# A change to a kernel

A Trainium2 kernel in raw Bass. Each change is traced through the code before it is run; then its result is given, and at the end why.

## The inputs

From the reference program:

~~~python
D_MODEL = 1024
BATCH = 1
SEQ = 256
DEPTH = 2
CHUNK = 64
Q_BLOCK = 128
N_MIXERS = 2
DIFF_HEADS = 8
DIFF_HEAD_DIM = D_MODEL // (2 * DIFF_HEADS)
SB_HEADS = 16
SB_HEAD_DIM = D_MODEL // SB_HEADS
N_GROUPS = 4
EXPERTS_PER_GROUP = 8
N_EXPERTS = N_GROUPS * EXPERTS_PER_GROUP
TOP_K = 2
EXPERT_HIDDEN = D_MODEL // 2
MOE_BLOCK = 128
RMS_EPS = 1e-6
SUBLN_EPS = 1e-5
CTX_LEN = 256
GRID_W = 64
F_GROUPS = 4
F_GROUP_DIM = D_MODEL // 16
F_WIDTH = F_GROUPS * F_GROUP_DIM
G_HEADS = 4
G_HEAD_DIM = D_MODEL // 16
G_WIDTH = G_HEADS * G_HEAD_DIM
CHUNK_2 = 128
A_HEADS = 8
A_NOPE = D_MODEL // 16
A_ROPE = D_MODEL // 32
A_V = D_MODEL // 16
A_QK = A_NOPE + A_ROPE
A_WIDTH = A_HEADS * A_V
Q_LORA = D_MODEL // 4
KV_LORA = D_MODEL // 8
MIX_WIDTH = F_WIDTH + G_WIDTH + A_WIDTH
IN_WIDTH = 2 * F_WIDTH + 3 * G_WIDTH + Q_LORA + KV_LORA + A_ROPE + A_WIDTH
ROPE_BASE = 10000.0
EPS = 1e-6
_drawn_inputs = setup_inputs
def setup_inputs(seed=0):
    out = dict(first_inputs(seed))
    for name, value in second_inputs(seed + 1).items():
        if name != "x":
            out[name + "_2"] = value
    return out
def setup_inputs(seed=0):
    import zlib
    import numpy as np
    out = dict(_drawn_inputs(seed))
    spreads = {}
    factors = {'norm1_g': 4.693,
     'norm2_g': 3.53,
     'diff_lambda_k1': 8.0,
     'diff_lambda_q2': 8.0,
     'diff_subln_g': 5.337,
     'router_group_b': 7.454,
     'router_expert_b': 5.4,
     'final_norm_g': 2.733,
     'ctx_2': 6.105,
     'b_mod_2': 6.091,
     'norm_g_2': 7.726,
     'g_ln_g_2': 8.0,
     'g_bs_2': 8.0,
     'q_a_g_2': 8.0,
     'w_uq_2': 2.834,
     'kv_a_g_2': 8.0,
     'q_norm_g_2': 8.0,
     'k_norm_g_2': 8.0}
    for name, (base, spread) in spreads.items():
        noise = np.random.default_rng([zlib.crc32(name.encode()), seed]).standard_normal(out[name].shape)
        drawn = base * np.exp(spread * noise) if base else spread * noise
        out[name] = __import__('jax').numpy.asarray(drawn.astype(out[name].dtype))
    for name, factor in factors.items():
        out[name] = (out[name] * factor).astype(out[name].dtype)
    return out
~~~

## The kernel

This version passes the check below. Parts that the changes do not touch are left out, as marked.

~~~python
from collections import namedtuple
from contextlib import ExitStack
import concourse.bass as bass
import numpy as np
from concourse import mybir
F32 = mybir.dt.float32
I32 = mybir.dt.int32
ALU = mybir.AluOpType
ACT = mybir.ActivationFunctionType
AX = mybir.AxisListType
P = 128
D = 1024
S = 256
TT = S // P
KT = D // P
HEADS_D = 8
HEADS_S = 16
HD = 64
NG, NE = 4, 8
NX = NG * NE
FH = 512
FK = FH // P
RING = 6
KEPT = 1
SLOT = KT * 512
NBIG = -1e30
A_HEADS, A_QK, A_NOPE, A_ROPE, A_V = 8, 96, 64, 32, 64
IN_W = 2208
WORK = 19140
SLOTS = 64
# ... lines 31 to 36 stand in the diff
            selw=QUAD, selT=2, scat=QUAD - 1, acc=TT, sel=NQ, logits=1, memb=1, rank_mm=1, gdiff=1, ediff=1, r_exp=2, picks=1)
COUNT = {n: (4, 4, 2, 4) for n in ("u_mm", "tok", "u_ss", "u_rms", "u_n", "u_tr", "uT")}
COUNT.update({n: (16, 16, 0, 16) for n in ("a_s", "a_max", "a_exp", "a_n", "a_tr", "a_pT")})
COUNT.update({n: (8, 8, 0, 8) for n in ("a_pv", "a_o")})
COUNT.update({n: (1, 1, 0, 1) for n in ("v_ss", "v_rms", "v_n", "wsT", "fa_mm", "fa", "ft_mm", "ft", "fm_mm", "f_out", "sg_mm",
                                        "g_out")})
COUNT.update({n: (1, 1, 1, 1) for n in ("c_ss", "c_rms", "c_mm", "cT")})
COUNT.update({n: (2, 2, 2, 2) for n in ("rms2", "h2", "c_n")})
COUNT.update({"h2T_mm": (4, 4, 4, 4), "h2T": (4, 8, 4, 8)})
COUNT.update({n: (10, 10, 2, 10) for n in ("in_mm", "proj")})
# ... lines 47 to 53 stand in the diff
CONST2_W = sum(w for _, w in CONST2_COLS)
def constants():
    i, j = np.arange(P)[:, None], np.arange(P)[None, :]
    k = np.arange(S)[None, :]
    def dist(q, k):
# ... lines 59 to 67 stand in the diff
    inv = (np.float32(10000.0) ** (-np.arange(0, half, 2, dtype=np.float32) / np.float32(half))).astype(np.float32)
    ar, ac = (pos // 64).astype(np.float32)[:, None] * inv, (pos % 64).astype(np.float32)[:, None] * inv
    ang = np.concatenate([ar, ar, ac, ac], 1)
    sign = np.repeat([-1.0, 1.0, -1.0, 1.0], A_ROPE // 4)
    tok = lambda a: np.asarray(a).reshape(TT, P, -1).transpose(1, 0, 2).reshape(P, -1)
    th = 2 * np.pi * ((pos[:, None] * pos[None, :]) % S) / S
    f = np.arange(HD)
    tf = 2 * np.pi * ((f[:, None] * f[None, :]) % HD) / HD
    scale = 1.0 / np.sqrt(S * HD)
    two = np.eye(2)
    second = np.concatenate([tok(np.cos(ang)), tok(np.sin(ang) * sign), tok(np.cos(th)), tok(np.sin(th)),
                             np.kron(two, np.cos(tf)) * scale, -np.kron(two, np.sin(tf)) * scale], 1)
    return {"consts": first.astype(np.float32), "consts2": second.astype(np.float32)}
class Chain:
    def __init__(self, eng, sem):
        self.eng, self.sem, self.n = eng, sem, 0
    def __call__(self, ins):
        self.n += 1
        ins.then_inc(self.sem, 1)
        self.eng.wait_ge(self.sem, self.n)
def build(nc, a, out):
    ctx = ExitStack()
    sb = lambda name, shape, dt=F32: ctx.enter_context(nc.sbuf_tensor(name, shape, dt))
    sems = {}
    def sem(name):
        if name not in sems:
            sems[name] = ctx.enter_context(nc.semaphore(name))
        return sems[name]
    with ctx:
        program(nc, a, out, sb, sem, ctx)
def program(nc, a, out, sb, sem, ctx):
    ring = sb("ring", [P, RING, SLOT])
    cst = sb("cst", [P, CONST_W])
    x = sb("x", [P, TT, D])
    rows = sb("rows", [P, 5, D])
    work = sb("work", [P, WORK])
# ... lines 104 to 109 stand in the diff
    modf = mod.rearrange("r (o n) -> o (r n)", o=1)
    expert_rows = nc.dram_tensor("expert_rows", ((NX - QUAD) * LIST, D), F32, kind="Internal").ap()
    C, at = {}, 0
    for name, w in CONST_COLS:
        C[name] = cst[:, at:at + w]
        at += w
    ident = C["ident"]
    hide = cst[:, 7 * P + SLOTS:10 * P + SLOTS]
    class Carver:
        def __init__(self, start=0):
            self.at = start
        def __call__(self, *shape):
            n = int(np.prod(shape))
            v = work[:, self.at:self.at + n]
            self.at += n
            assert self.at <= WORK, self.at
            names = "abcd"[:len(shape)]
# ... lines 127 to 131 left out
    base = carve.at
    line = rows[:, 4, 512:1024]
    r_w = work[:, WORK - 324:WORK - 36].rearrange("p (t n) -> p t n", t=KT)
    r_b = work[:, WORK - 36:WORK]
# ... lines 136 to 185 left out
    HS_W = QUAD * LIST + SLOTS - LIST
    hS = carve(4 * D)[:, 0:2 * KT * HS_W].rearrange("p (b t n) -> p b t n", b=2, t=KT)
    sel = carve(2, TT, QUAD, LIST)
    carve(2 * TT * QUAD * (SLOTS - LIST))
# ... lines 190 to 193 left out
    outb = carve(2, FH)
    gate2 = rows[:, 4, 0:FH]
# ... lines 196 to 198 left out
    TAIL = NX - QUAD
    ACC = (1, 3, 4, 7)
    GATHER = (3, 1)
    selw = [t_.rearrange("p (e t k n) -> p e t k n", e=QUAD, t=TT, k=2) for t_ in (work[:, 4416:5440], rows[:, 2, :])]
    selT = work[:, hS_at:hS_at + 1024].rearrange("p (e t q) -> p e t q", e=QUAD, t=TT)
# ... lines 204 to 212 left out
    assert carve.at <= WORK - 324
    class Cut:
        def __init__(self):
            self.at = 0
        def __call__(self, *shape):
            n = int(np.prod(shape))
# ... lines 219 to 227 left out
    g4, g4b, g4c, og, eg = (cut(TT, NG) for _ in range(5))
    e32, e32b, memb, spot, fits, share2 = (cut(TT, NX) for _ in range(6))
    hot = cut(2, TT, NX)
    e8, e8b, o1, o2, t8 = (cut(TT, NE) for _ in range(5))
# ... lines 232 to 249 left out
    def down_done(eng, l, e):
        down = expert_item(l, e, 2)
        eng.wait_ge(*((sem("early_used"), EARLY[0] * l + e + 1) if e < EARLY[l] else (free(down), turn_of(down) + 1)))
    SPLIT_AT = 7
    SPLIT = expert_item(1, SPLIT_AT, 0)
    def gu_bank(l, e):
        return bank[0 if l or e >= TAIL else e % 2]
    def down_bank(l, e):
        return 5 + (0 if l and e < TAIL else e % 2)
    def slot(n):
        return n % RING if n < SPLIT else (n - SPLIT) % (RING - KEPT)
    def turn_of(n):
        return sum(slot(m) == slot(n) for m in range(n))
    def loaded(eng, n):
        eng.wait_ge(sem(f"loaded{slot(n)}"), 16 * (turn_of(n) + (slot(n) >= 4)))
    def free(n):
        return sem(f"used{slot(n)}")
    def wslot(n, rows_, cols):
        return ring[:, slot(n), :].rearrange("p (t n) -> p t n", t=rows_)[:, :, 0:cols] if cols else None
    def first_in(t):
        return ring[:, t // 2, t % 2 * 2048:(t % 2 + 1) * 2048]
    def wdown(n):
        return ring[:, slot(n), :].rearrange("p (t n) -> p t n", t=FK)
    OVER_BANKS = (1, 3, 4, 6)
    TURN = ((4, 5, 6, 3), (4, 5, 6, 0))
    def pair_half(n0, t, half):
        lo, hi = sorted((slot(n0), slot(n0 + 1)))
        c = t * 512 + half * S
# ... lines 278 to 282 left out
    class Cut2:
        def __init__(self, first, count):
            self.room, self.at = ring[:, first:first + count, :].rearrange("p r n -> p (r n)"), 0
        def __call__(self, *shape):
            n = int(np.prod(shape))
# ... lines 288 to 292 left out
    cut2 = Cut2(RING - KEPT, KEPT)
    ROPE_W = 2 * TT * A_ROPE
    cst2 = cut2(CONST2_W - ROPE_W)
    w_uq, w_ukv = cut2(2, 768), cut2(1024)
    assert cut2.at <= KEPT * SLOT
    wsT = cst[:, P:5 * P].rearrange("p (h q) -> p h q", h=4)
    gains, at = [], 7 * P + SLOTS
    for w in (256, P, A_QK, A_QK, HD, ROPE_W):
        gains.append(cst[:, at:at + w])
        at += w
    qa_g, kva_g, qn_g, kn_g, ln_g, rope = gains
    assert at <= 13 * P + SLOTS
    mix_y = rows[:, 3, :].rearrange("p (c s) -> p c s", c=4)
    v_y = work[:, rt_free:rt_free + 1024].rearrange("p (t h e) -> p t h e", t=TT, h=A_HEADS)
    cut2 = Cut2(2, RING - KEPT - 2)
# ... lines 308 to 312 left out
    assert cut2.at <= (RING - KEPT - 2) * SLOT
# ... lines 314 to 352 left out
    for name, w in CONST2_COLS:
        C2[name] = rope[:, at:at + w] if at < ROPE_W else cst2[:, at - ROPE_W:at - ROPE_W + w]
# ... lines 355 to 395 left out
    def section(p, s_):
        w = SECTIONS[s_][1]
        at_ = WEIGHTS2.index((p, s_)) % 2 if p else slot(y0_item(ORDER[0].index(s_)))
# ... lines 399 to 410 left out
    def y0_step(front, attention, e, half):
        j = 2 * (e - Y0_STEP0) + half - 1
# ... lines 413 to 424 left out
    def small_weights(eng, l, name):
        put = lambda dst, src, s_: eng.dma_start(dst, src).then_inc(sem(s_), 16)
        mix_weights(eng, 3 * l, name)
        put(w_uq, a["w_uq_2"][l].rearrange("(c p) n -> p c n", p=P), name)
        put(w_ukv, a["w_ukv_2"][l], name)
        put(bsr, a["g_bs_2"][l], name)
        for t_, src in ((qa_g, "q_a_g_2"), (kva_g, "kv_a_g_2"), (qn_g, "q_norm_g_2"), (kn_g, "k_norm_g_2"),
                         (ln_g, "g_ln_g_2")):
            put(t_, a[src][l:l + 1, :].to_broadcast((P, a[src].shape[1])), name)
    def small_in(eng, p):
        eng.wait_ge(*((sem("small_in"), 192), (sem("small_x"), 32), (sem("pool_weights"), 128 + 160))[min(p, 2)])
# ... lines 436 to 438 left out
    def sp_second(sp):
        last = expert_item(1, NX - 1, 2)
        sp.wait_ge(free(last), turn_of(last) + 1)
# ... lines 442 to 471 left out
    def pool_second(pool):
# ... lines 473 to 482 left out
        small_weights(pool, 1, "pool_weights")
# ... lines 484 to 557 left out
    def take_fill(act, link, copy, p, n, b):
# ... lines 559 to 562 left out
        half = w // 2
# ... lines 564 to 566 left out
        elif s_ in ("f", "gq"):
            lo = s_ == "gq"
            link(nc.scalar.activation(dst[:, i, c0:c0 + half], src[:, 0:half], ACT.Silu if lo else ACT.Copy))
            ins = nc.scalar.activation(dst[:, i, c0 + half:c0 + w], src[:, half:w], ACT.Copy if lo else ACT.Silu)
# ... lines 571 to 574 left out
        V = nc.vector
# ... lines 576 to 596 left out
    def c_norm(dve, link, p):
        V = nc.vector
        s = p % 2
        small_in(dve, p)
# ... lines 601 to 617 left out
        V = nc.vector
# ... lines 619 to 632 left out
    def v_norm(dve, link, p):
        V = nc.vector
        g_, _, r_ = v_views(p)
        small_in(dve, p)
# ... lines 637 to 767 left out
        V = nc.vector
# ... lines 769 to 845 left out
        V = nc.vector
# ... lines 847 to 912 left out
    def pe_steps(pe, mm):
        T = nc.tensor
        def turn_c(p):
# ... lines 916 to 925 left out
            small_in(pe, p)
# ... lines 927 to 1115 left out
    def _(sp):
        def room(n):
            if n >= RING:
                sp.wait_ge(free(n), turn_of(n))
        def weight(l, n):
# ... lines 1121 to 1128 left out
            sp.dma_start(wslot(L_BASE[l] + n, KT, 512), src).then_inc(sem(f"loaded{slot(L_BASE[l] + n)}"), 16)
# ... lines 1130 to 1138 left out
        def early(l, n):
            if n != M_BASE[l] + RING:
                return
            sp.wait_ge(sem("ada_used"), KT * (LAST0, LAST1)[l])
            for e in range(EARLY[l]):
                w = a["expert_w_down"][l, e].rearrange("(t p) n -> p t n", p=P)
# ... lines 1145 to 1149 left out
        def pieces(l, e, n0, pair):
# ... lines 1151 to 1153 left out
            for q in range(count):
                for j, name in enumerate(pair):
                    w = a[name][l, e].rearrange("(p t) n -> p t n", p=P)
                    ts = slice(KT // count * q, KT // count * (q + 1))
                    done = sem(f"loaded{slot(n0 + j)}") if q == count - 1 else sem(f"first_in{gate_at + q}")
                    sp.dma_start(wslot(n0 + j, KT, 512)[:, ts, :], w[:, ts, :]).then_inc(done, 16)
            room(n0 + 2)
            w = a["expert_w_down"][l, e].rearrange("(t p) n -> p t n", p=P)
            for q in range(2):
                done = sem(f"loaded{slot(n0 + 2)}") if q else sem(f"first_in{(7, 5)[e - NX + 2]}")
                sp.dma_start(wdown(n0 + 2)[:, 2 * q:2 * q + 2, :], w[:, 2 * q:2 * q + 2, :]).then_inc(done, 16)
        def expert(l, e):
            if l and e in Y0_AT:
# ... lines 1167 to 1169 left out
                sp.dma_start(section(0, s_), w_in_part(0, s_)).then_inc(sem(f"loaded{slot(n)}"), 16)
            n0 = expert_item(l, e, 0)
            pair = ("expert_w_gate", "expert_w_up") if slot(n0) < slot(n0 + 1) else ("expert_w_up", "expert_w_gate")
# ... lines 1173 to 1175 left out
            for j, name in enumerate(pair):
                early(l, n0 + j)
                room(n0 + j)
                sp.dma_start(wslot(n0 + j, KT, 512), a[name][l, e].rearrange("(p t) n -> p t n", p=P)).then_inc(
                    sem(f"loaded{slot(n0 + j)}"), 16)
# ... lines 1181 to 1184 left out
            sp.dma_start(wdown(n0 + 2), a["expert_w_down"][l, e].rearrange("(t p) n -> p t n", p=P)).then_inc(
                sem(f"loaded{slot(n0 + 2)}"), 16)
        def overflow(l):
            last = expert_item(l, TAIL - 1, 2)
            for n in range(last - RING + l * KEPT + 1, last + 1):
                sp.wait_ge(free(n), turn_of(n) + 1)
            for e in range(NX):
# ... lines 1192 to 1195 left out
                sp.dma_start(wdown(2), a["expert_w_down"][l, e].rearrange("(t p) n -> p t n", p=P)).then_inc(sem(f"over_in{l}"), 16)
            sp.wait_ge(sem(f"over_pe{l}"), 5 * NOVER * NX)
        for l in range(2):
# ... lines 1199 to 1202 left out
            for e in range(NX):
                if e == TAIL:
                    sp.wait_ge(sem("cnt"), EACH["cnt"] * l + 1)
                    fullest = sp.value_load(most[0:1, 0:1], min_val=0, max_val=S)
                    with sp.If(fullest > LIST):
# ... lines 1208 to 1211 left out
    def _(pool):
# ... lines 1213 to 1237 left out
        def norm_load(n):
            l, half = n // 2, n % 2
            r = 6 * l + 3 * half
            pool.wait_ge(sem("h_done"), TT * n)
            for dst, src in zip(col_set[n], (mod[r + 1:r + 2, :], mod[r:r + 1, :], a["norm2_g" if half else "norm1_g"][l:l + 1, :])):
                pool.dma_start(dst, src.rearrange("a (p t) -> p (a t)", p=P)).then_inc(sem("norm_in"), 16)
        def gate2_load(l):
            if l:
                pool.wait_ge(sem("out_ev"), NX * l)
            r = 6 * l + 5
            for k in range(2):
                pool.dma_start(gate2[k * SLOTS:(k + 1) * SLOTS, :], mod[r:r + 1, k * FH:(k + 1) * FH].to_broadcast(
                    (SLOTS, FH))).then_inc(sem("gate2_in"), 16)
        def router_load(l):
            pool.dma_start(r_w[:, :, 0:NG], a["router_group_w"][l].rearrange("(p t) n -> p t n", t=KT)).then_inc(sem("pool_weights"), 16)
            pool.dma_start(r_w[:, :, NG:], a["router_expert_w"][l].rearrange("(p t) n -> p t n", t=KT)).then_inc(sem("pool_weights"), 16)
# ... lines 1254 to 1259 stand in the diff
        for k, name in enumerate(("diff_lambda_q1", "diff_lambda_k1", "diff_lambda_q2", "diff_lambda_k2")):
            pool.dma_start(lqk[:, k, :], a[name][0:1, :].to_broadcast((P, HD))).then_inc(sem("lam_in"), 16)
        pool.dma_start(sub_col, a["diff_subln_g"][0:1, :].rearrange("a p -> p a")).then_inc(sem("lam_in"), 16)
        pool.wait_ge(sem("first_mm"), 1)
        ada_bias(1)
        for l in range(2):
            for i in range(8 * LAST0) if l == 0 else range(8 * LAST0 + 3, 8 * LAST1):
                ada_load(i)
                g = i // 8
                if g > LAST0 * l and i % 8 == 2:
                    ada_store(g)
                if g > LAST0 * l and i % 8 == 4:
                    stored(g)
                    ada_bias(g + 1)
                    if g in (1, 5):
                        row_load(2, mod[6 * l + 2:6 * l + 3, :].to_broadcast((P, D)), "gate1_in")
                    if g in (2, 6):
                        norm_load(2 * l + 1)
                        gate2_load(l)
                if i == 2:
                    router_load(0)
                if i == 8 * LAST0 + 6:
                    pool.wait_ge(sem("logits"), 1)
                    router_load(1)
            if l == 0:
                ada_store(LAST0)
                stored(LAST0)
                norm_load(2)
                ada_bias(LAST0 + 1)
            else:
                pool.wait_ge(sem("x_done"), 3)
# ... lines 1291 to 1305 stand in the diff
                pool.wait_ge(sem("a_s"), every("a_s", 0))
            for t in range(TT):
                for k in range(2):
                    pool.indirect_dma_start(
                        y_rows[l][k][:, t, :], None, expert_rows,
                        bass.IndirectOffsetOnAxis(ap=picks[:, 2 * t + k:2 * t + k + 1], axis=0)).then_inc(sem(f"y_rows{t}"), 16)
            if l == 0:
                for i in range(8 * LAST0, 8 * LAST0 + 3):
                    ada_load(i)
            else:
                pool.wait_ge(sem("v_ss"), 1)
                norm_rows(pool, 1)
        stored(LAST1)
        pool_second(pool)
    def stick_act(act, link, copy):
        act.preload_act_table_set("natural_log_exp_and_others")
        for k in range(HEADS_S + 2):
# ... lines 1323 to 1339 left out
    def _(act):
        link = Chain(act, sem("act_step"))
# ... lines 1342 to 1365 left out
        def take_qkv(l):
            for i in range(12):
                act.wait_ge(sem("qkv_mm"), EACH["qkv_mm"] * l + i + 1)
# ... lines 1369 to 1390 left out
            copy(o[:, u % 2, (u // 2) * P:(u // 2 + 1) * P], pv)
            c = 64 + u % 2 * HEADS_D + u // 2
            nc.scalar.activation(o_sq[:, u % 8, :], pv, ACT.Square, accum_out=small[:, c:c + 1]).then_inc(sem("a_o"), 1)
        def sub_root():
            act.wait_ge(sem("a_o"), 16)
            link(nc.scalar.activation(small[:, 80:96], small[:, 64:80], ACT.Ln, scale=1.0 / P, bias=small[:, 41:42]))
            nc.scalar.activation(small[:, 80:96], small[:, 80:96], ACT.Exp, scale=-0.5).then_inc(sem("sub_rms"), 1)
        def take_oT(l):
            for j in range(4):
                act.wait_ge(sem("oT_mm"), j + 1)
                nc.scalar.activation(oT[:, 2 * j:2 * j + 2, :], bank[j][:].rearrange("p (t s) -> p t s", t=2), ACT.Copy,
                                     scale=sub_col).then_inc(sem("oT"), 1)
        def take_gathered(l, c, b):
            act.wait_ge(sem("gat_mm"), EACH["gat_mm"] * l + c + 1)
            gain, shift, _ = col_set[2 * l + 1]
            for k in range(2):
                t = 2 * (c % QUAD) + k
# ... lines 1408 to 1418 stand in the diff
                act.wait_ge(o_pe, 5 * step + 1)
                copy(o_selT.rearrange("p t n -> p (t n)"), bank[2][:, 0:S]).then_inc(o_act_done, 1)
                gain, shift, _ = col_set[2 * l + 1]
                for t in range(KT):
                    ins = nc.scalar.activation(o_h[:, t, :], bank[4][:, t * SLOTS:(t + 1) * SLOTS], ACT.Identity,
                                               scale=gain[:, t:t + 1], bias=shift[:, t:t + 1])
                ins.then_inc(o_act_done, 1)
                act.wait_ge(o_pe, 5 * step + 2)
                nc.scalar.activation(o_act, bank[0][:, 0:S], ACT.Silu).then_inc(o_act_done, 1)
                act.wait_ge(o_pe, 5 * step + 3)
                copy(o_hidT.rearrange("p j n -> p (j n)"), bank[2][:, 0:S]).then_inc(o_act_done, 1)
        def experts(l):
            front, attention = act_steps(act, link, copy)[4:]
            act.preload_act_table(ACT.Silu)
            for c in range(QUAD):
                take_gathered(l, c, 3 + c)
# ... lines 1435 to 1441 stand in the diff
                        overflow(l)
                    for j in range(2):
                        act.wait_ge(sem("selT_mm"), EACH["selT"] * l + j + 1)
                        copy(selT[:, 2 * j:2 * j + 2].rearrange("p e t q -> p (e t q)"), bank[(4, 7)[j]]).then_inc(sem("selT"), 1)
                if l and e in (2, 3):
                    take_turned(act, copy, 0, range(4 * e - 8, 4 * e - 4), Y0_BANKS)
                if l and e in Y0_AT:
                    k = Y0_AT.index(e)
                    for i in range(TT):
                        take_fill(act, link, copy, 0, TT * k + i, Y0_BANKS[i])
                    act.sem_inc(free(y0_item(k)), 1)
                if l:
                    y0_step(front, attention, e, 0)
                    if y0_roots(e):
                        act.preload_act_table(ACT.Silu)
                act.wait_ge(sem("gu"), EACH["gu"] * l + e + 1)
                act.sem_inc(free(n0), 1)
                act.sem_inc(free(n0 + 1), 1)
                nc.scalar.activation(s_act, gu_bank(l, e)[:, 0:S], ACT.Silu).then_inc(sem("silu"), 1)
                act.wait_ge(sem("hid_tr"), EACH["hid_tr"] * l + e + 1)
# ... lines 1462 to 1469 stand in the diff
                if l:
                    y0_step(front, attention, e, 1)
            act.preload_act_table(ACT.Sqrt)
        act.wait_ge(sem("cond_in"), 48)
        nc.scalar.activation(cond, cond, ACT.Silu).then_inc(sem("cond"), 1)
        for l in range(2):
            square_norm(2 * l)
            take_hT(2 * l)
            take_qkv(l)
            if l == 0:
                act.preload_act_table_set("natural_log_exp_and_others")
                act.wait_ge(sem("lam_dot"), 1)
                nc.scalar.activation(lvec[:, 2:4], lvec[:, 0:2], ACT.Exp).then_inc(sem("lam_exp"), 1)
                for k in range(16 + 4):
                    if k < 16:
                        diff_exp(k)
                    if 3 <= k < 19:
                        diff_awT(k - 3)
                    if k >= 4:
                        diff_out(k - 4)
                sub_root()
                take_oT(l)
            else:
                stick_act(act, link, copy)
            square_norm(2 * l + 1)
            scale_rows(2 * l + 1)
            if l:
                for t in range(TT):
                    stream_rms(act, link, 0, t)
            act.wait_ge(sem("gdiff"), EACH["gdiff"] * l + 1)
            nc.scalar.activation(eg, g4c, ACT.Exp).then_inc(sem("r_exp"), 1)
            act.wait_ge(sem("ediff"), EACH["ediff"] * l + 1)
            nc.scalar.activation(ex, den, ACT.Exp).then_inc(sem("r_exp"), 1)
            experts(l)
        square_norm(4)
        act_second(act, link, copy)
    @block.vector
    def _(dve):
        link = Chain(dve, sem("dve_step"))
        V = nc.vector
        def ada_take(g):
# ... lines 1511 to 1532 left out
        def first_norm():
# ... lines 1534 to 1536 left out
            dve.wait_ge(free(3), 1)
# ... lines 1538 to 1546 left out
        def router_prep(l):
            gain, shift, _ = col_set[2 * l + 1]
            of_chunk = lambda c_: c_.unsqueeze(2).to_broadcast((P, KT, NG + NX))
            part = kT.rearrange("p a b -> p (a b)")[:, 0:KT * (NG + NX)].rearrange("p (t n) -> p t n", t=KT)
# ... lines 1551 to 1553 left out
            V.tensor_reduce(kT[:, 2, 0:NG + NX], part.rearrange("p t n -> p n t"), AX.X, ALU.add).then_inc(sem("r_bias"), 1)
            link(V.tensor_tensor(r_w, r_w, of_chunk(gain), ALU.mult))
            dve.wait_ge(sem("r_bias"), 2 * l + 2)
            link(V.tensor_tensor(r_b, r_b, bank[5][:, 0:NG + NX], ALU.add))
        def update_x(n, name, scr):
            gate = rows[:, 2, :]
            dve.wait_ge(sem("gate1_in"), 16 * (n // 2 + 1))
            for i in range(4):
                t, hf = i // 2, i % 2
                dve.wait_ge(sem(name), EACH[name] * (n // 2) + i + 1)
# ... lines 1564 to 1574 left out
        def diff_scores(u):
# ... lines 1576 to 1579 left out
            dist = C["dist1" if qt else "dist0"].unsqueeze(1).to_broadcast((P, 2, nk))
# ... lines 1581 to 1597 left out
        def router(l):
            bc = lambda t, n_: t.unsqueeze(2).to_broadcast((P, TT, n_))
            dve.wait_ge(sem("pool_weights"), 64 * (l + 1))
            dve.wait_ge(sem("logits"), EACH["logits"] * l + 1)
            link(V.memset(hS[:, :, :, QUAD * LIST:], 0.0))
            logits = bank[1][:, 0:TT * (NG + NX)].rearrange("p (t n) -> p t n", t=TT)
            lg, le = logits[:, :, 0:NG], logits[:, :, NG:]
            for t in range(TT):
                link(V.scalar_tensor_tensor(g4[:, t], lg[:, t], rstd[:, t:t + 1], r_b[:, 0:NG], ALU.mult, ALU.add))
                link(V.scalar_tensor_tensor(e32[:, t], le[:, t], rstd[:, t:t + 1], r_b[:, NG:], ALU.mult, ALU.add))
# ... lines 1608 to 1613 left out
            first_max(og, g4, gm, g4b, C["prio4"], NG)
            V.tensor_tensor(g4c, g4, bc(gm, NG), ALU.subtract).then_inc(sem("gdiff"), 1)
            e4 = e32.rearrange("p t (g e) -> p t g e", g=NG)
            e4b = e32b.rearrange("p t (g e) -> p t g e", g=NG)
            for t in range(TT):
                link(V.tensor_tensor(e4b[:, t], e4[:, t], og[:, t].unsqueeze(2).to_broadcast((P, NG, NE)), ALU.mult))
            link(V.tensor_reduce(e8, e32b.rearrange("p t (g e) -> p t e g", g=NG), AX.X, ALU.add))
            first_max(o1, e8, m1, t8, C["prio8"], NE)
            link(V.scalar_tensor_tensor(e8b, o1, -3e38, e8, ALU.mult, ALU.add))
            first_max(o2, e8b, m2, t8, C["prio8"], NE)
            V.tensor_tensor(den, m2, m1, ALU.subtract).then_inc(sem("ediff"), 1)
            for k, o_ in enumerate((o1, o2)):
                link(V.tensor_tensor(hot[:, k].rearrange("p t (g e) -> p t g e", g=NG),
                                     o_.unsqueeze(2).to_broadcast((P, TT, NG, NE)),
                                     og.unsqueeze(3).to_broadcast((P, TT, NG, NE)), ALU.mult))
            V.tensor_tensor(memb, hot[:, 0], hot[:, 1], ALU.add).then_inc(sem("memb"), 1)
            dve.wait_ge(sem("r_exp"), EACH["r_exp"] * l + 2)
# ... lines 1631 to 1635 left out
            dve.wait_ge(sem("rank_mm"), EACH["rank_mm"] * l + 1)
            rank = bank[2][:, 0:TT * NX].rearrange("p (t e) -> p t e", t=TT)
            link(V.scalar_tensor_tensor(place, memb, -2.0 * S, rank, ALU.mult, ALU.add))
            for q in range(2):
                pick(l, q)
            link(V.tensor_reduce(small[0:1, 304:305], bank[2][0:1, TT * NX:TT * NX + NX], AX.X, ALU.max))
            V.tensor_copy(most[0:1, 0:1], small[0:1, 304:305]).then_inc(sem("cnt"), 1)
            link(V.scalar_tensor_tensor(spot, rank, LIST - 1.0, C["ebase"].unsqueeze(1).to_broadcast((P, TT, NX)), ALU.min, ALU.add))
            link(V.tensor_scalar(fits, rank, LIST - 0.5, None, ALU.is_lt))
            link(V.memset(spot[:, :, TAIL:], 0.0))
            link(V.memset(fits[:, :, TAIL:], 0.0))
            for k, part in enumerate((share, share2)):
                link(V.tensor_tensor(part, hot[:, k], w12[:, k, :].unsqueeze(2).to_broadcast((P, TT, NX)), ALU.mult))
            link(V.tensor_tensor(share, share, share2, ALU.add))
            for k in range(2):
                link(V.tensor_tensor(share2, hot[:, k], fits, ALU.mult))
                link(V.tensor_reduce(kept[:, k, :], share2, AX.X, ALU.add))
# ... lines 1653 to 1658 stand in the diff
                            place[:, :, QUAD * q:QUAD * q + QUAD].unsqueeze(3).to_broadcast((P, TT, QUAD, LIST)),
                            ALU.is_equal).then_inc(sem("sel"), 1)
        def choose_tail(l, i):
            e = TAIL + i
            if i == 0:
                link(V.memset(selw[l], 0.0))
            w_ = selw[l][:, i, :, :, 0:LIST]
            link(V.tensor_tensor(w_, C["iota"][:, 0:LIST].unsqueeze(1).unsqueeze(1).to_broadcast((P, TT, 2, LIST)),
                                 place[:, :, e:e + 1].unsqueeze(3).to_broadcast((P, TT, 2, LIST)), ALU.is_equal))
            V.tensor_tensor(w_, w_, share[:, :, e:e + 1].unsqueeze(3).to_broadcast((P, TT, 2, LIST)), ALU.mult).then_inc(
                sem("selw"), 1)
        def add_rows(l, t):
            dve.wait_ge(sem(f"y_rows{t}"), 32 * (l + 1))
            for k, w_ in enumerate((w1, w2)):
                link(V.scalar_tensor_tensor(x[:, t, :], y_rows[l][k][:, t, :], w_[:, t:t + 1], x[:, t, :], ALU.mult, ALU.add))
        def combine(l):
            n = 2 * l + 1
            if l == 0:
                gain_cols(n + 1)
            for t in range(TT):
                dve.wait_ge(sem("acc"), EACH["acc"] * l + t + 1)
                link(V.tensor_tensor(x[:, t, 0:FH], x[:, t, 0:FH], bank[ACC[2 * t]], ALU.add))
                V.tensor_tensor(x[:, t, FH:], x[:, t, FH:], bank[ACC[2 * t + 1]], ALU.add).then_inc(
# ... lines 1682 to 1686 left out
        def overflow(l):
            at = cst[:, 5 * P:7 * P + SLOTS]
            o_pe, o_act_done, o_dve = (sem(f"over_{n_}{l}") for n_ in ("pe", "act", "dve"))
            for step in range(NX * NOVER):
                e, j = step // NOVER, step % NOVER
                V.tensor_tensor(o_sel, at[:, LIST + j * SLOTS:LIST + (j + 1) * SLOTS].unsqueeze(1).unsqueeze(1).to_broadcast(
                    (P, TT, 2, SLOTS)), place[:, :, e:e + 1].unsqueeze(3).to_broadcast((P, TT, 2, SLOTS)),
# ... lines 1694 to 1699 left out
                for i, b in enumerate(OVER_BANKS):
                    t, k = i // 2, i % 2
                    x_ = x[:, t, k * FH:(k + 1) * FH]
# ... lines 1703 to 1705 left out
        def experts(l):
            front, attention = dve_steps(dve, link)[2:]
            dve.wait_ge(sem("gate2_in"), 32 * (l + 1))
            for e in range(NX):
# ... lines 1710 to 1713 left out
                dve.wait_ge(sem("silu"), EACH["silu"] * l + e + 1)
                V.tensor_tensor(hid, s_act, gu_bank(l, e)[:, S:2 * S], ALU.mult).then_inc(sem("hid"), 1)
                q = e // QUAD
                if e % QUAD == 1 and q + 2 < NQ:
                    dve.wait_ge(sem("gat_mm"), EACH["gat_mm"] * l + QUAD * (q + 1))
                    pick(l, q + 2)
                if l and e < TT:
                    if e == 0:
                        gain2(dve, link, 0)
                    stream_scale(dve, link, 0, e)
                    stream_shift(0, e)
                if l and e == Y0_AT[-1]:
                    c_squares(dve, link, 0)
                    v_squares(dve, link, 0)
                if l and e == Y0_STEP0:
                    v_norm(dve, link, 0)
                if l:
                    y0_step(front, attention, e, 1)
                if TAIL - QUAD <= e < TAIL:
                    choose_tail(l, e - TAIL + QUAD)
                if e >= NX - TT:
                    add_rows(l, e - NX + TT)
                down_done(dve, l, e)
# ... lines 1737 to 1743 stand in the diff
                    fullest = dve.value_load(most[0:1, 0:1], min_val=0, max_val=S)
                    with dve.If(fullest > LIST):
                        overflow(l)
        link(V.memset(line, 0.0))
        V.memset(bank[7], 0.0).then_inc(sem("line_zero"), 1)
        link(V.memset(small[:, 40:41], 1e-6))
        V.memset(small[:, 41:42], 1e-5).then_inc(sem("eps"), 1)
        dve.wait_ge(sem("cond"), 1)
        first_norm()
        for l in range(2):
            for g in SUMMED[2 * l:2 * l + 2]:
                ada_sum(g)
                ada_take(g)
            if l == 0:
                dve.wait_ge(sem("lam_in"), 16 * 5)
                link(V.tensor_tensor(lqk[:, 0:4:2, :], lqk[:, 0:4:2, :], lqk[:, 1:4:2, :], ALU.mult))
                V.tensor_reduce(lvec[:, 0:2], lqk[:, 0:4:2, :], AX.X, ALU.add).then_inc(sem("lam_dot"), 1)
# ... lines 1761 to 1777 left out
            else:
                link(V.tensor_scalar(hide, C["strict"], 1.0, -NBIG, ALU.subtract, ALU.mult))
                for k in range(HEADS_S + 1):
                    if k == 10:
                        ada_take(7)
                    if k < HEADS_S:
# ... lines 1784 to 1788 left out
                        V.tensor_tensor(sb_sp[:, k % 2, :], sb_sp[:, k % 2, :], C["strict"], ALU.mult).then_inc(sem("s_sp"), 1)
# ... lines 1790 to 1811 left out
    def _(pe):
# ... lines 1813 to 1815 left out
        def ada_item(i):
            g, t, cs = group_of(i), i % KT, conds_of(group_of(i))
            if g in SUMMED:
                pe.wait_ge(sem("ada_sum"), SUMMED.index(g) + 1)
                pe.wait_ge(*((sem("ada_row"), g - 1) if g > 1 else (sem("first_line"), 1)))
                for k in range(4):
                    ins = mm(bank[7][32 * k:32 * k + 1, :], C["ones"][:, 0:1], ada_in[:, i % 3, 512 * k:512 * (k + 1)], True, True)
# ... lines 1823 to 1845 left out
        def qkv(l):
            b = L_BASE[l]
            for i in range(12):
# ... lines 1849 to 1851 left out
                if i >= 4:
                    pe.wait_ge(sem("qkv"), EACH["qkv"] * l + i - 3)
                w = wslot(n, KT, 512)
                if i < 8:
# ... lines 1856 to 1861 left out
                    if i % 2:
                        ins.then_inc(free(n), 1)
                        pe.wait_ge(free(n), turn_of(n) + 1)
# ... lines 1865 to 1867 left out
                else:
# ... lines 1869 to 1871 left out
                    if tile:
                        ins.then_inc(free(n), 1)
                        pe.wait_ge(free(n), turn_of(n) + 1)
# ... lines 1875 to 1879 left out
        def projection(l):
# ... lines 1881 to 1883 left out
            for i in range(4):
# ... lines 1885 to 1889 left out
                if i == 0:
                    pe.wait_ge(sem("r_bias"), 2 * l + 1)
                    mm(bank[5][:, 0:NG + NX], C["ones"], kT[:, 2, 0:NG + NX], True, True).then_inc(sem("r_bias"), 1)
            for hf in range(2):
                pe.wait_ge(sem("proj_mm"), EACH["proj_mm"] * l + 4)
                pe.sem_inc(free(b + 6 + hf), 1)
# ... lines 1896 to 1940 left out
        def stick_attention():
            pe.wait_ge(sem("qkv"), 24)
            for k in range(HEADS_S + 2):
# ... lines 1944 to 1950 left out
                if 1 <= k <= HEADS_S:
# ... lines 1952 to 1954 left out
                    mm(b[:, 0:S], C["suffix"], s[:, 0:S], False, True)
                    mm(b[:, P:S], C["minus"], s[:, S:384], False, True)
                    mm(b[:, S:384], C["suffix"], s[:, S:384], False, True).then_inc(sem("s_c"), 1)
# ... lines 1958 to 1972 left out
        def router(l):
            pe.wait_ge(sem("pool_weights"), 64 * (l + 1))
            for tile in range(TT):
                for t in range(KT):
# ... lines 1977 to 1979 left out
                    ins = mm(bank[1][:, tile * (NG + NX):(tile + 1) * (NG + NX)], lhs, r_w[:, t, :], t == 0, t == KT - 1)
# ... lines 1981 to 1984 left out
            pe.wait_ge(sem("memb"), EACH["memb"] * l + 1)
            r = bank[2]
            mm(r[:, 0:NX], C["before"], memb[:, 0], True, True)
            mm(r[:, NX:2 * NX], C["ones"], memb[:, 0], True, False)
            mm(r[:, NX:2 * NX], C["before"], memb[:, 1], False, True)
            mm(r[:, 2 * NX:3 * NX], C["ones"], memb[:, 0], True, False)
            mm(r[:, 2 * NX:3 * NX], C["ones"], memb[:, 1], False, True).then_inc(sem("rank_mm"), 1)
            pe.wait_ge(sem("h_done"), TT * (2 * l + 2))
            pe.wait_ge(sem("sel"), EACH["sel"] * l + 1)
            for c in range(QUAD):
                for i in range(2):
                    ins = gather(sel[:, 0], 2 * c + i, bank[3 + c][:, i * S:i * S + QUAD * LIST])
# ... lines 1997 to 2001 left out
        def gate_up(n0, who, b, piece=None):
            for t in range(KT):
                if piece:
                    piece(t)
                for half in range(2):
                    ins = mm(b[half * SLOTS:(half + 1) * SLOTS, :], who[:, t, :], pair_half(n0, t, half), t == 0, t == KT - 1)
# ... lines 2008 to 2028 left out
        def down(n, src, b, early=None, piece=None):
            w = early or [wdown(n)[:, t, :] for t in range(FK)]
            for t in range(FK):
                if piece:
                    piece(t)
                for k in range(2):
                    ins = mm(bank[b][k * SLOTS:(k + 1) * SLOTS, :], src[:, t % 2, t // 2 * SLOTS:(t // 2 + 1) * SLOTS],
                             w[t][:, k * 512:(k + 1) * 512], t == 0, t == FK - 1)
            return ins
        def overflow(l):
            o_pe, o_act_done, o_dve = (sem(f"over_{n_}{l}") for n_ in ("pe", "act", "dve"))
            pe.wait_ge(sem("out_ev"), EACH["out_ev"] * l + TAIL)
            for step in range(NX * NOVER):
# ... lines 2042 to 2046 left out
                for t in range(KT):
                    ins = gather(o_sel[:, :, 0], t, bank[4][:, t * SLOTS:(t + 1) * SLOTS])
# ... lines 2049 to 2056 left out
                for i, b in enumerate(OVER_BANKS):
                    t, k = i // 2, i % 2
                    half = slice(k * SLOTS, (k + 1) * SLOTS)
                    ins = mm(bank[b], o_selT[half, t, :], o_out[half, :], True, True)
                ins.then_inc(o_pe, 1)
                pe.wait_ge(o_dve, 4 * step + 4)
        def turn_tail(l):
            for i in range(QUAD):
# ... lines 2065 to 2069 left out
        def scatter(l, e):
            if e == TAIL:
                pe.wait_ge(sem("selT"), EACH["selT"] * (l + 1))
            pe.wait_ge(sem("out_ev"), EACH["out_ev"] * l + e + 1)
            for t in range(TT):
                for k in range(2):
                    half = slice(k * SLOTS, (k + 1) * SLOTS)
                    ins = mm(bank[ACC[2 * t + k]], selT[half, e - TAIL, t, :], outb[half, e % 2, :], e == TAIL, e == NX - 1)
# ... lines 2078 to 2081 left out
        def experts(l):
            front, attention = pe_steps(pe, mm)[3:]
            for e in range(NX):
                n0, q, i = expert_item(l, e, 0), e // QUAD, e % QUAD
# ... lines 2086 to 2095 left out
                if e == TAIL:
                    pe.wait_ge(sem("cnt"), EACH["cnt"] * l + 1)
                    fullest = pe.value_load(most[0:1, 0:1], min_val=0, max_val=S)
                    with pe.If(fullest > LIST):
                        overflow(l)
                    pe.wait_ge(sem("selw"), EACH["selw"] * (l + 1))
# ... lines 2102 to 2107 left out
                if i == 0:
                    pe.wait_ge(sem("hS"), EACH["hS"] * l + QUAD * (q + 1))
# ... lines 2110 to 2112 left out
                gate_up(n0, hS[:, q % 2, :, i * LIST:i * LIST + SLOTS], gu_bank(l, e),
                        gate_piece(l, e, n0) if e >= NX - 2 else None).then_inc(sem("gu"), 1)
                if e > TAIL:
                    scatter(l, e - 1)
                if q + 1 < NQ:
                    pe.wait_ge(sem("sel"), EACH["sel"] * l + q + 2)
                    pe.wait_ge(sem("hS"), EACH["hS"] * l + QUAD * (q + 1) + i)
                    gather(sel[:, (q + 1) % 2], 2 * i, bank[GATHER[l]][:, 0:QUAD * LIST])
                if l:
                    y0_step(front, attention, e, 1)
                pe.wait_ge(sem("hid"), EACH["hid"] * l + e + 1)
                turn(hid).then_inc(sem("hid_tr"), 1)
                if q + 1 < NQ:
                    gather(sel[:, (q + 1) % 2], 2 * i + 1, bank[GATHER[l]][:, S:S + QUAD * LIST]).then_inc(sem("gat_mm"), 1)
# ... lines 2127 to 2130 left out
                pe.wait_ge(sem("hidT"), EACH["hidT"] * l + e + 1)
                if l and 0 < e <= TAIL:
                    pe.wait_ge(sem("out_ev"), EACH["out_ev"] * l + e)
                elif e >= 2:
                    pe.wait_ge(sem("out_ev"), EACH["out_ev"] * l + e - 1)
                ins = down(n0 + 2, hidT, down_bank(l, e), early_down(l, e) if e < EARLY[l] else None,
                           down_piece(l, e, n0) if e >= NX - 2 else None)
                ins.then_inc(sem("early_used") if e < EARLY[l] else free(n0 + 2), 1)
# ... lines 2139 to 2142 left out
        for t in range(KT):
# ... lines 2144 to 2146 left out
            if t % 2:
                ins.then_inc(free(t // 2), 1)
# ... lines 2149 to 2170 left out
NAMES = (
    "x", "c", "norm1_g", "norm2_g", "ada_w", "ada_b", "diff_w_in", "diff_w_out", "diff_lambda_q1", "diff_lambda_k1",
    "diff_lambda_q2", "diff_lambda_k2", "diff_subln_g", "sb_w_in", "sb_w_out", "router_group_w", "router_group_b",
    "router_expert_w", "router_expert_b", "expert_w_gate", "expert_w_up", "expert_w_down", "final_norm_g", "c_2", "ctx_2",
# ... lines 2175 to 2177 left out
def kernel(**inputs):
# ... lines 2179 to 2181 left out
    arrays = {n: np.ascontiguousarray(inputs[n]) for n in NAMES}
# ... lines 2183 to 2188 left out
~~~

## The check

Each version is built for the chip and then run in the instruction-level simulator with its race detector on. The run must end, and the outputs must be finite and agree with the reference within bounds. A version can fail by a data race, a semaphore race, a deadlock, NaN or inf, wrong values, a read of memory that it has not written, or a refusal by the build. The simulator fills memory that was never written with NaN and refuses most reads of bytes that still belong to an earlier tile.

## Change 1, to the kernel above

~~~diff
--- before.py
+++ after.py
@@ -31,6 +31,7 @@
 QUAD = 4
 NQ = NX // QUAD
 LIST = 48
+NO_ROW = 100000
 NOVER = -(-(S - LIST) // SLOTS)
 EACH = dict(qkv_mm=12, qkv=12, proj_mm=4, oT=4, cnt=1, gat_mm=NX, hS=NX, gu=NX, silu=NX, hid=NX, hid_tr=NX, hidT=NX,
             out_ev=NX,
@@ -47,7 +48,7 @@
 COUNT.update({n: (4, 4, 0, 4) for n in ("out_mm", "out_used")})
 COUNT.update({n: (2, 2, 0, 2) for n in ("mixT_mm", "mixT")})
 CONST_COLS = (("ident", P), ("suffix", P), ("minus", P), ("ones", P), ("before", P), ("iota", P), ("iota_over", P), ("iota_end", SLOTS),
-              ("dist0", P), ("dist1", S), ("strict", 3 * P), ("prio4", NG), ("prio8", NE), ("ebase", NX))
+              ("dist0", P), ("dist1", S), ("strict", 3 * P), ("prio4", NG), ("prio8", NE), ("ebase", NX), ("place_no", 1), ("row_no", NX - QUAD))
 CONST_W = sum(w for _, w in CONST_COLS)
 CONST2_COLS = (("rope_cos", TT * A_ROPE), ("rope_sin", TT * A_ROPE), ("dft_cos", TT * S), ("dft_sin", TT * S),
                ("grp_cos", P), ("grp_sin", P))
@@ -59,9 +60,11 @@
         return np.where(k // 64 <= q // 64, -np.abs(q - k), NBIG)
     strict = np.concatenate([j > i, np.ones((P, P)), j > i], 1)
     row = np.ones((P, 1))
+    place_no, half = np.arange(P)[:, None] % SLOTS, np.arange(P)[:, None] // SLOTS
+    row_no = 2 * (LIST * np.arange(NX - QUAD) + place_no) + half + NO_ROW * (place_no >= LIST)
     parts = dict(ident=i == j, suffix=-(i >= j).astype(float), minus=-np.ones((P, P)), ones=np.ones((P, P)), before=i < j,
                  iota=row * j - 2 * S, iota_over=row * (j + P) - 2 * S, iota_end=row * np.arange(S, S + SLOTS) - 2 * S, dist0=dist(i, j), dist1=dist(i + P, k), strict=strict,
-                 prio4=row * (NG - np.arange(NG)), prio8=row * (NE - np.arange(NE)), ebase=row * LIST * np.arange(NX))
+                 prio4=row * (NG - np.arange(NG)), prio8=row * (NE - np.arange(NE)), ebase=row * LIST * np.arange(NX), place_no=np.where(place_no, place_no, -1), row_no=row_no)
     first = np.concatenate([np.asarray(parts[n], np.float32) for n, _ in CONST_COLS], 1)
     pos = np.arange(S)
     half = A_ROPE // 2
@@ -104,6 +107,7 @@
     small = sb("small", [P, 512])
     most = sb("most", [1, 1], I32)
     picks = sb("picks", [P, 2 * TT], I32)
+    targets = sb("targets", [P, NX - QUAD], I32)
     psum = ctx.enter_context(nc.psum_tensor("psum", [P, 8, 512], F32))
     bank = [psum[:, i, :] for i in range(8)]
     mod = nc.dram_tensor("mod_scratch", (24, D), F32, kind="Internal").ap()
@@ -1254,6 +1258,18 @@
             pool.dma_start(r_b[:, 0:NG], a["router_group_b"][l:l + 1, :].to_broadcast((P, NG))).then_inc(sem("pool_weights"), 16)
             pool.dma_start(r_b[:, NG:NG + NX], a["router_expert_b"][l:l + 1].rearrange("a g e -> a (g e)")
                            .to_broadcast((P, NX))).then_inc(sem("pool_weights"), 16)
+        def store(l, e):
+            pool.wait_ge(sem("out_ev"), EACH["out_ev"] * l + e + 1)
+            pool.indirect_dma_start(
+                expert_rows.rearrange("r (k n) -> (r k) n", k=2), bass.IndirectOffsetOnAxis(ap=targets[:, e:e + 1], axis=0),
+                outb[:, e % 2, :], None, bounds_check=2 * TAIL * LIST - 1, oob_is_err=False).then_inc(sem(f"out_st{e % 2}"), 16)
+        def keep_second():
+            for n in range(SPLIT - RING, SPLIT):
+                if slot(n) >= RING - KEPT:
+                    pool.wait_ge(free(n), turn_of(n) + 1)
+            small_weights(pool, 0, "small_in")
+            pool.dma_start(rope, a["consts2"][:, 0:ROPE_W]).then_inc(sem("small_in"), 16)
+            pool.dma_start(cst2, a["consts2"][:, ROPE_W:]).then_inc(sem("small_in"), 16)
         pool.wait_ge(sem("line_zero"), 1)
         pool.dma_start(line_rows(0, 4, 0), a["ada_b"][0:1, 0:2048].rearrange("a (k n) -> (a k) n", k=4)).then_inc(sem("first_bias"), 16)
         pool.dma_start(line_rows(0, 2, 1), a["norm1_g"][0:1, :].rearrange("a (k n) -> (a k) n", k=2)).then_inc(sem("first_bias"), 16)
@@ -1291,15 +1307,13 @@
                 pool.dma_start(y_raw, a["ctx_2"][0].rearrange("(t p) d -> p t d", p=P)).then_inc(sem("y_in"), 16)
                 norm_rows(pool, 0)
                 ada_store(LAST1)
-                for n in range(SPLIT - RING, SPLIT):
-                    if slot(n) >= RING - KEPT:
-                        pool.wait_ge(free(n), turn_of(n) + 1)
-                small_weights(pool, 0, "small_in")
-                pool.dma_start(rope, a["consts2"][:, 0:ROPE_W]).then_inc(sem("small_in"), 16)
-                pool.dma_start(cst2, a["consts2"][:, ROPE_W:]).then_inc(sem("small_in"), 16)
             pool.wait_ge(sem("picks"), l + 1)
+            for e in range(TAIL):
+                store(l, e)
+                if l and e == SPLIT_AT - 1:
+                    keep_second()
             for par in range(2):
-                pool.wait_ge(sem(f"out_st{par}"), 32 * TAIL // 2 * (l + 1))
+                pool.wait_ge(sem(f"out_st{par}"), 16 * TAIL // 2 * (l + 1))
             pool.wait_ge(sem("selT"), EACH["selT"] * (l + 1))
             if l:
                 row_load(2, a["final_norm_g"].rearrange("(a n) -> a n", a=1).to_broadcast((P, D)), "norm_in")
@@ -1408,11 +1422,6 @@
                 ins = nc.scalar.activation(hS[:, c // QUAD % 2, t, 0:QUAD * LIST], bank[b][:, k * S:k * S + QUAD * LIST],
                                            ACT.Identity, scale=gain[:, t:t + 1], bias=shift[:, t:t + 1])
             ins.then_inc(sem("hS"), 1)
-        def store(l, e):
-            act.wait_ge(sem("out_ev"), EACH["out_ev"] * l + e + 1)
-            for k in range(2):
-                act.dma_start(expert_rows[e * LIST:(e + 1) * LIST, k * FH:(k + 1) * FH],
-                              outb[k * SLOTS:k * SLOTS + LIST, e % 2, :]).then_inc(sem(f"out_st{e % 2}"), 16)
         def overflow(l):
             o_pe, o_act_done = sem(f"over_pe{l}"), sem(f"over_act{l}")
             for step in range(NX * NOVER):
@@ -1435,7 +1444,6 @@
             for e in range(NX):
                 n0 = expert_item(l, e, 0)
                 if e == TAIL:
-                    store(l, e - 1)
                     act.wait_ge(sem("cnt"), EACH["cnt"] * l + 1)
                     fullest = act.value_load(most[0:1, 0:1], min_val=0, max_val=S)
                     with act.If(fullest > LIST):
@@ -1462,8 +1470,6 @@
                 copy(hidT.rearrange("p j n -> p (j n)"), bank[2][:, 0:S]).then_inc(sem("hidT"), 1)
                 if e < NX - QUAD:
                     take_gathered(l, QUAD + e, GATHER[l])
-                if 0 < e < TAIL:
-                    store(l, e - 1)
                 if l and e == Y0_AT[-1]:
                     c_root(act, link, 0)
                     v_root(act, 0)
@@ -1653,6 +1659,8 @@
                 link(V.tensor_tensor(share2, hot[:, k], spot, ALU.mult))
                 link(V.tensor_reduce(row_of[:, k, :], share2, AX.X, ALU.add))
             link(V.tensor_tensor(w12, w12, kept, ALU.mult))
+            link(V.tensor_scalar(e32[:, 0, 0:TAIL], bank[2][:, 2 * NX:2 * NX + TAIL], C["place_no"], float(NO_ROW), ALU.is_le, ALU.mult))
+            link(V.tensor_tensor(targets[:], e32[:, 0, 0:TAIL], C["row_no"], ALU.add))
             V.tensor_copy(picks.rearrange("p (t k) -> p k t", t=TT), row_of).then_inc(sem("picks"), 1)
         def pick(l, q):
             V.tensor_tensor(sel[:, q % 2], C["iota"][:, 0:LIST].unsqueeze(1).unsqueeze(1).to_broadcast((P, TT, QUAD, LIST)),
@@ -1737,7 +1745,7 @@
                 if e >= TAIL + 2:
                     dve.wait_ge(sem("scat"), EACH["scat"] * l + e - TAIL - 1)
                 elif e >= 2 or l:
-                    dve.wait_ge(sem(f"out_st{e % 2}"), 32 * (TAIL // 2 * l + e // 2))
+                    dve.wait_ge(sem(f"out_st{e % 2}"), 16 * (TAIL // 2 * l + e // 2))
                 V.tensor_tensor(outb[:, e % 2, :], bank[down_bank(l, e)], gate2, ALU.mult).then_inc(sem("out_ev"), 1)
                 if e == TAIL - 1:
                     dve.wait_ge(sem("cnt"), EACH["cnt"] * l + 1)
~~~

### Trace

1. The hunks in order.
 - `NO_ROW = 100000` is new.
 - `CONST_COLS` gains `place_no` (1) and `row_no` (28) at its end, and `constants()` fills them.
 - `targets`, [128, 28] int32, is a new SBUF tensor.
 - On Pool, `store` becomes an indirect scatter of `outb[:, e % 2, :]` into `expert_rows`, adding 16 to `out_st{e % 2}`. `keep_second` takes over the small-weights block.
 - The Pool body runs 28 stores after `picks`, with `keep_second` after e=6 of layer 1. The `out_st` total changes from 32 to 16 per store.
 - On ACT, `store` and its two calls go.
 - On DVE, two ops build `targets` from bank 2 through `e32`, and the `out_st` wait changes from 32 to 16.

2. Space. Bytes per partition: ring 6·4096·4 = 98304; cst (1772+29)·4 = 7204; x 8192; rows 20480; work 76560; small 2048; most 4; picks 16; targets 112. The sum is 212920. The Trainium skill gives about 208 KiB usable, that is 212992, so 72 bytes remain. Starts rounded up to 16 bytes would end at 212944, still inside; starts rounded up to 32 would end at 213008, which is 16 too many. The printed lines show no rounding, and `WORK = 19140` gives 76560, not a multiple of 32. By plain sum it fits, with a thin residual risk.

3. Constants. `place_no` is [128,1], p % 64 with 0 replaced by -1. `row_no` is (128,28): 2·(48e + place) + half, plus 100000 where place ≥ 48. Does the local `half` spoil the later code? `half = A_ROPE // 2` reassigns it before its next use. The columns go at the end, so `hide` and `gains`, which count from column 7P+64, do not move.

4. Targets arithmetic. `bank[2][:, 2 * NX:2 * NX + TAIL]` is written by two matmuls with `C["ones"]`, so every partition holds the total count of each expert. `is_le` then `mult` gives 100000 where count ≤ place. With count 5: places 0..4 give 0, place 5 gives 100000. For e=1, p=66 (place 2, half 1), the target is 2·50+1 = 101; place 50 gives at least 100000. For e=27, p=111 (place 47, half 1): 2·(1296+47)+1 = 2687, the bound `2 * TAIL * LIST - 1` exactly. All values are exact in fp32. The view `(r k) n` puts half k of row r at 2r+k, and `outb` holds half k on partitions 64k.., from the two `k` matmuls in `down`. Valid indices are unique.

5. Can a gather read a row never stored? A kept token has rank < 47.5 and rank < count, so its place is stored in both halves. A token not kept has all-zero `share2`, so `row_of` = 0: row 0 of expert 0. Place 0 compares count ≤ -1, which is never true, so that row is always stored even when expert 0 is empty. Its content is finite and its weight is zero through `kept`. The -1 closes this.

6. Operands and lifetime. The `tensor_scalar` reads one PSUM tensor and an SBUF pointer scalar, with an fp32 immediate; all start at partition 0. The add writes int32 from two fp32 SBUF inputs. `e32` was last read for `e4b`, and it lies in the same run of cuts as `memb`, `spot` and `fits`, used earlier in `router`. Both ops go through `link`, so they finish before `picks` is incremented, and Pool waits for `picks` at l+1. Could PE overwrite bank 2 first? The hidden transpose waits for `hid`, which DVE issues in `experts`, after `router`; the initial gathers use banks 3 to 6.

7. Semaphore counts. Each layer has 14 stores per parity. DVE waits 16·(14l + e//2): e=2 gives 16, store 0; e=26 gives 208, 13 stores; l=1, e=0 gives 224, all of layer 0's even stores; e=28 gives 224 for l=0. Pool's wait is 16·14·(l+1) = 224, then 448. Can two stores in flight share a semaphore? Store e+2 waits for `out_ev` of e+2, and DVE waited for store e before it, so one is in flight per parity. The Trainium skill says only the full 16 means the data landed; the waits are for full multiples.

8. Deadlock. Pool already waited here for every store of the layer, so in layer 0 the later loads are held no longer than before. DVE at e waits for store e-2, which in layer 0 needs only `out_ev` e-2. In layer 1, `keep_second` sits after store 6, which needs `out_ev` of e=6; the slot-5 item among SPLIT-6..SPLIT-1 is freed by ACT's `sem_inc` at e=7, before DVE first waits for a store behind `keep_second`, at e=9. Could DVE need `small_in` before finishing e=6? It is waited for in `v_norm` at `Y0_STEP0`, after the squares at `Y0_AT[-1]`. Input turning runs at e=2 and 3 and the fills for 2208 columns follow, so that step falls well after 6; the constant itself is left out. The increments of `small_in` are the same calls as before.

9. ACT's removed waits on `out_ev`. Is `hidT` now overwritten while PE's `down` still reads it? ACT waits for `hid_tr` of e+1, a transpose issued after `down(e)`, and the Trainium skill states matmuls start and complete in program order. In the tail no store existed and the same order served. `s_act` is rewritten after `gu` of e+1, issued after PE's wait for `hid` e. In `overflow`, ACT waits for `o_pe`, and PE waits for `out_ev` at TAIL before its first step. No ordering hung on the removed waits.

10. Reuse across layers. Layer 1 rewrites `expert_rows` after layer 0's gathers: DVE waits for `y_rows{t}` in `add_rows` before any layer 1 `out_ev`, and Pool waits for that. `targets` is rewritten after DVE's waits at e=28 and 29 saw all layer 0 stores. Layer 1's gathers follow both `out_st` waits, so every scatter has landed.

11. Weighing. The riskiest new access is the gather of rows the scatter may skip; the always-stored place 0 and the count test close it. What remains is the 72-byte margin and the unseen `Y0_STEP0`. Neither shows a failure in the printed lines, so the forecast is a pass, with a refusal for space as the next likeliest end.

Verdict before the run: it passes the check (chance of passing: 77 in 100).

### Result

The version was refused by the build.

~~~text
AssertionError: ran out of SBUF while allocating tensor most (dt.int32[1, 1]); need 4B, have 0B (base=229344, top=229344)
  line 2194, in kernel: build(nc, a, out)
  line 100, in build: program(nc, a, out, sb, sem, ctx)
  line 108, in program: most = sb("most", [1, 1], I32)
  line 93, in <lambda>: sb = lambda name, shape, dt=F32: ctx.enter_context(nc.sbuf_tensor(name, shape, dt))
~~~

## Trying a fix

The build has no SBUF left before `most`: it asks for 4 bytes and base and top are both 229344. Trace step 2 trusted a plain sum. With likely 32-byte rounding, `ring` to `small` take 212832 bytes, so they start at 16512. Originally `cst` had 1772 columns, 7104 bytes rounded, which left 128 bytes: 32 each for `most` and `picks`, 64 over. The change's `CONST_COLS` line makes 1801 columns, 7232 bytes, and uses all 128; `targets` would need 128 more. A repair must win back the added space. `ebase` is 48·(iota+512), and `row_no` differs between experts only by 96 each. Deriving both from `iota` leaves 1742 columns, 6976 bytes, 128 fewer than originally, which pays for `targets`. Shrinking `WORK` would rest on unseen slack.

~~~diff
--- before.py
+++ after.py
@@ -49,5 +49,5 @@
 COUNT.update({n: (2, 2, 0, 2) for n in ("mixT_mm", "mixT")})
 CONST_COLS = (("ident", P), ("suffix", P), ("minus", P), ("ones", P), ("before", P), ("iota", P), ("iota_over", P), ("iota_end", SLOTS),
-              ("dist0", P), ("dist1", S), ("strict", 3 * P), ("prio4", NG), ("prio8", NE), ("ebase", NX), ("place_no", 1), ("row_no", NX - QUAD))
+              ("dist0", P), ("dist1", S), ("strict", 3 * P), ("prio4", NG), ("prio8", NE), ("place_no", 1), ("row_no", 1))
 CONST_W = sum(w for _, w in CONST_COLS)
 CONST2_COLS = (("rope_cos", TT * A_ROPE), ("rope_sin", TT * A_ROPE), ("dft_cos", TT * S), ("dft_sin", TT * S),
@@ -62,8 +62,8 @@
     row = np.ones((P, 1))
     place_no, half = np.arange(P)[:, None] % SLOTS, np.arange(P)[:, None] // SLOTS
-    row_no = 2 * (LIST * np.arange(NX - QUAD) + place_no) + half + NO_ROW * (place_no >= LIST)
+    row_no = 2 * place_no + half + NO_ROW * (place_no >= LIST) + 4 * LIST * S
     parts = dict(ident=i == j, suffix=-(i >= j).astype(float), minus=-np.ones((P, P)), ones=np.ones((P, P)), before=i < j,
                  iota=row * j - 2 * S, iota_over=row * (j + P) - 2 * S, iota_end=row * np.arange(S, S + SLOTS) - 2 * S, dist0=dist(i, j), dist1=dist(i + P, k), strict=strict,
-                 prio4=row * (NG - np.arange(NG)), prio8=row * (NE - np.arange(NE)), ebase=row * LIST * np.arange(NX), place_no=np.where(place_no, place_no, -1), row_no=row_no)
+                 prio4=row * (NG - np.arange(NG)), prio8=row * (NE - np.arange(NE)), place_no=np.where(place_no, place_no, -1), row_no=row_no)
     first = np.concatenate([np.asarray(parts[n], np.float32) for n, _ in CONST_COLS], 1)
     pos = np.arange(S)
@@ -1647,5 +1647,7 @@
             link(V.tensor_reduce(small[0:1, 304:305], bank[2][0:1, TT * NX:TT * NX + NX], AX.X, ALU.max))
             V.tensor_copy(most[0:1, 0:1], small[0:1, 304:305]).then_inc(sem("cnt"), 1)
-            link(V.scalar_tensor_tensor(spot, rank, LIST - 1.0, C["ebase"].unsqueeze(1).to_broadcast((P, TT, NX)), ALU.min, ALU.add))
+            link(V.tensor_scalar(spot, rank, LIST - 1.0, 2.0 * S * LIST, ALU.min, ALU.add))
+            link(V.scalar_tensor_tensor(spot, C["iota"][:, 0:NX].unsqueeze(1).to_broadcast((P, TT, NX)), float(LIST), spot,
+                                        ALU.mult, ALU.add))
             link(V.tensor_scalar(fits, rank, LIST - 0.5, None, ALU.is_lt))
             link(V.memset(spot[:, :, TAIL:], 0.0))
@@ -1661,5 +1663,6 @@
             link(V.tensor_tensor(w12, w12, kept, ALU.mult))
             link(V.tensor_scalar(e32[:, 0, 0:TAIL], bank[2][:, 2 * NX:2 * NX + TAIL], C["place_no"], float(NO_ROW), ALU.is_le, ALU.mult))
-            link(V.tensor_tensor(targets[:], e32[:, 0, 0:TAIL], C["row_no"], ALU.add))
+            link(V.tensor_scalar(e32[:, 0, 0:TAIL], e32[:, 0, 0:TAIL], C["row_no"], None, ALU.add))
+            link(V.scalar_tensor_tensor(targets[:], C["iota"][:, 0:TAIL], 2.0 * LIST, e32[:, 0, 0:TAIL], ALU.mult, ALU.add))
             V.tensor_copy(picks.rearrange("p (t k) -> p k t", t=TT), row_of).then_inc(sem("picks"), 1)
         def pick(l, q):
~~~

The constants shrink by 128 rounded bytes and `targets` costs 128, so the total equals the version that passed. The offsets 24576 and 49152 cancel against `iota`, and every value is an exact fp32 integer; the last valid target stays 2687. `iota` is still needed by `pick`, so it is intact. Risks are a left-out use of `ebase` and faults the allocation error hid, above all in the scatter with its bounds check or the moved small loads. A pass is likelier. Chance of passing: 77 in 100.

The patched version passed the check.

The run confirms that the space now suffices and that scatter, gathers and derived constants pass together; the 32-byte rounding stays inferred, and the patched version was not run on a chip. The patch cures the shortage and keeps the scatter on Pool. It gives up only the stored `ebase` and per-expert `row_no` columns, for one more chained DVE operation in `targets` and one in `spot`. Putting `picks` and `targets`, 4 and 28 columns, in one tensor would save rounding too, but not enough alone.

## Why change 1 failed

The deciding rule is the allocator's, seen in the message: base plus need may not pass top. The 16 KiB scratch that the Trainium skill names in its SBUF size table accounts for most of the space below `ring`; the little that remains there is unexplained. The passing kernel was protected by a small remainder, about 64 bytes if starts are rounded to 32.

The trace in hindsight. Step 2 went wrong. It added the plain bytes correctly to 212920, then set them against exactly 212992, although the skill's figure is "about 208 KiB". That treated 72 bytes as real margin.

The step had its own warning. It found that rounding starts to 32 would end at 213008, 16 bytes too many, and closed with "The printed lines show no rounding". Neither the absence of rounding nor the exact reserve was established. `WORK = 19140` settled neither, since a tensor's size says nothing about where the next one starts.

What could be seen beforehand: 228 new bytes against a remainder of only 300 by the kindest count, with the room only approximate. Step 11 then ranked refusal for space second behind a pass, so the cause was seen and underrated.

The later steps were not tested by the first run, since no program was built; the patched version's pass is in line with their forecast. Step 5 also holds a false sentence, which did not decide the result: `row_of` is summed from `hot` times `spot`, not `fits`, so a token past `LIST` in an expert below `TAIL` points at place 47 of that expert rather than at row 0. That row is stored, because the expert's count is then above 48.

To carry over. When a change adds even a hundred bytes of SBUF per partition to a kernel already near the limit, sum the tensors with padded starts as well as plain ones, and treat a margin smaller than the unknown padding and reserve as a likely refusal.
